# A change to a kernel

A Trainium2 kernel in Tile. Each change is traced through the code before it is run; then its result is given, and at the end why.

## The inputs

From the reference program:

~~~python
D_MODEL = 2048
BATCH = 1
SEQ = 256
DEPTH = 1
CHUNK = 64
Q_BLOCK = 128
EPS = 1e-6
NEG_INF = -1e30
MLA_HEADS = 16
MLA_Q_RANK = 768
MLA_KV_RANK = 512
MLA_NOPE = 128
MLA_ROPE = 64
MLA_V = 128
MLA_QK = MLA_NOPE + MLA_ROPE
ROPE_THETA = 10000.0
DIFF_HEADS = 8
DIFF_HEAD_DIM = 128
DIFF_V = 2 * DIFF_HEAD_DIM
N_BRANCH = 2
MLA_MIX = MLA_HEADS * MLA_V
DIFF_MIX = DIFF_HEADS * DIFF_V
D_FF = -(-8 * D_MODEL // (3 * 256)) * 256
IN_SIZES = (MLA_Q_RANK, MLA_KV_RANK, MLA_ROPE,
            DIFF_HEADS * 2 * DIFF_HEAD_DIM, DIFF_HEADS * 2 * DIFF_HEAD_DIM, DIFF_MIX,
            N_BRANCH * D_MODEL)
D_IN = sum(IN_SIZES)
kernel_name = "hybrid_mla_diffattn_gated_block"
_drawn_inputs = setup_inputs
def setup_inputs(seed: int = 0) -> dict:
    key = jax.random.key(seed)
    ks = jax.random.split(key, 24)
    def w(k, shape, fan_in):
        return jax.random.normal(k, shape, jnp.float32) * (fan_in ** -0.5)
    def gain(k, shape):
        return 1.0 + 0.02 * jax.random.normal(k, shape, jnp.float32)
    L = DEPTH
    return {
        "x": jax.random.normal(ks[0], (BATCH, SEQ, D_MODEL), jnp.float32),
        "attn_norm_g": gain(ks[1], (L, D_MODEL)),
        "w_in": w(ks[2], (L, D_MODEL, D_IN), D_MODEL),
        "b_gate": 0.01 * jax.random.normal(ks[3], (L, N_BRANCH * D_MODEL), jnp.float32),
        "q_norm_g": gain(ks[4], (L, MLA_Q_RANK)),
        "w_uq": w(ks[5], (L, MLA_Q_RANK, MLA_HEADS * MLA_QK), MLA_Q_RANK),
        "kv_norm_g": gain(ks[6], (L, MLA_KV_RANK)),
        "w_ukv": w(ks[7], (L, MLA_KV_RANK, MLA_HEADS * (MLA_NOPE + MLA_V)), MLA_KV_RANK),
        "lambda_q1": 0.1 * jax.random.normal(ks[8], (L, DIFF_HEAD_DIM), jnp.float32),
        "lambda_k1": 0.1 * jax.random.normal(ks[9], (L, DIFF_HEAD_DIM), jnp.float32),
        "lambda_q2": 0.1 * jax.random.normal(ks[10], (L, DIFF_HEAD_DIM), jnp.float32),
        "lambda_k2": 0.1 * jax.random.normal(ks[11], (L, DIFF_HEAD_DIM), jnp.float32),
        "diff_norm_g": gain(ks[12], (L, DIFF_V)),
        "w_mla_proj": w(ks[13], (L, MLA_MIX, D_MODEL), MLA_MIX),
        "w_diff_proj": w(ks[14], (L, DIFF_MIX, D_MODEL), DIFF_MIX),
        "w_out": w(ks[15], (L, D_MODEL, D_MODEL), D_MODEL),
        "ffn_norm_g": gain(ks[16], (L, D_MODEL)),
        "w_ffn_gate": w(ks[17], (L, D_MODEL, D_FF), D_MODEL),
        "w_ffn_up": w(ks[18], (L, D_MODEL, D_FF), D_MODEL),
        "w_ffn_down": w(ks[19], (L, D_FF, D_MODEL), D_FF),
        "final_norm_g": gain(ks[20], (D_MODEL,)),
    }
def setup_inputs(seed=0):
    import zlib
    import numpy as np
    out = dict(_drawn_inputs(seed))
    spreads = {}
    factors = {'attn_norm_g': 3.394,
     'b_gate': 21.472,
     'q_norm_g': 8.0,
     'kv_norm_g': 8.0,
     'lambda_k1': 2.71,
     'diff_norm_g': 26.2,
     'ffn_norm_g': 13.033,
     'final_norm_g': 23.776}
    for name, (base, spread) in spreads.items():
        noise = np.random.default_rng([zlib.crc32(name.encode()), seed]).standard_normal(out[name].shape)
        drawn = base * np.exp(spread * noise) if base else spread * noise
        out[name] = __import__('jax').numpy.asarray(drawn.astype(out[name].dtype))
    for name, factor in factors.items():
        out[name] = (out[name] * factor).astype(out[name].dtype)
    return out
~~~

## The kernel

This version passes the check below.

~~~python
import math
from contextlib import ExitStack
import concourse.bass as bass
import concourse.tile as tile
from concourse import mybir
from concourse._compat import with_exitstack
F32 = mybir.dt.float32
F32R = mybir.dt.float32r
AF = mybir.ActivationFunctionType
ALU = mybir.AluOpType
AX = mybir.AxisListType
P = 128
S = 256
D = 2048
EPS = 1e-6
NEG = -1e30
QR, KVR, ROPE = 768, 512, 64
NH, NOPE, VD = 16, 128, 128
QK = NOPE + ROPE
DH, DD = 8, 128
DV = 2 * DD
LAMBDA_INIT = 0.8 - 0.6 * math.exp(-0.3 * 0)
O_DQ = QR + KVR + ROPE
O_DK = O_DQ + DH * 2 * DD
O_DV = O_DK + DH * 2 * DD
O_G = O_DV + DH * DV
G_END = 42
NF = 11
SEVEN = (0, 2, 4)
TWO = (0, 2)
C_ID, C_DIST, C_COS, C_SIN, C_END = 0, 128, 512, 640, 768
@with_exitstack
def hybrid_block(ctx: ExitStack, tc: tile.TileContext, x, xT, gains, w_lat, w_kr, w_dqk, w_dv, w_g0, w_g1, b_gate,
                 w_qn, w_qr, w_kn, w_v, lq1, lk1, lq2, lk2, diff_norm_g, w_mla, w_diff, w_out, w_gu, w_fd,
                 final_norm_g, consts, out):
    nc = tc.nc
    n_tile = [0]
    def nm(s):
        n_tile[0] += 1
        return f"{s}_{n_tile[0]}"
    const = ctx.enter_context(tc.tile_pool(name="const", bufs=1))
    up = ctx.enter_context(tc.tile_pool(name="up", bufs=1))
    st = ctx.enter_context(tc.tile_pool(name="st", bufs=1))
    dram = ctx.enter_context(tc.tile_pool(name="dram", bufs=1, space=bass.MemoryType.DRAM))
    wp = ctx.enter_context(tc.tile_pool(name="wp", bufs=1))
    ps = ctx.enter_context(tc.tile_pool(name="ps", bufs=1, space=bass.MemoryType.PSUM))
    top = []
    def next_pool():
        if top:
            top.pop().close()
        top.append(ExitStack())
        ctx.push(top[-1])
        return top[-1].enter_context(tc.tile_pool(name=nm("top"), bufs=1, reuse_waits="tile"))
    def lt(dt=F32, shape=(P, 2, S)):
        return up.tile(list(shape), dt, tag="L", name=nm("L"), bufs=48)
    def sc(shape=(P, 512), dt=F32):
        return up.tile(list(shape), dt, tag="s", name=nm("s"), bufs=8)
    def nt(shape=(P, 512), dt=F32):
        return up.tile(list(shape), dt, tag="n", name=nm("n"), bufs=4)
    def stat(n=2):
        return st.tile([P, n], F32, tag="stat", name=nm("stat"), bufs=24, padded_shape=[P, 8])
    def mmps():
        return ps.tile([P, 512], F32, tag="mm", name=nm("mm"), bufs=4)
    def trps(shape=(P, 2, S)):
        return ps.tile(list(shape), F32, tag="ps", name=nm("ps"), bufs=4)
    def vt():
        return pool.tile([P, 4, VD], F32R, tag="v", name=nm("v"), bufs=6)
    mhalf = const.tile([P, 8], F32, name="mhalf")
    nc.gpsimd.memset(mhalf, -0.5)
    first = const.tile([P, 8], F32, name="first")
    nc.scalar.copy(first, mhalf)
    gT = const.tile([P, G_END], F32, name="gT")
    nc.scalar.dma_start(out=gT, in_=gains)
    def split(src, hi, lo, scale=None):
        if scale is None:
            nc.scalar.copy(hi, src)
            nc.vector.tensor_tensor(out=lo, in0=src, in1=hi.bitcast(F32), op=ALU.subtract)
        else:
            nc.scalar.activation(out=hi, in_=src, func=AF.Copy, scale=scale)
            nc.vector.scalar_tensor_tensor(out=lo, in0=src, scalar=scale, in1=hi.bitcast(F32),
                                           op0=ALU.mult, op1=ALU.subtract)
    def transpose_split(blocks, alloc, scales=None):
        res = []
        for j0 in range(0, len(blocks), 2):
            pair = blocks[j0:j0 + 2]
            tp = trps()
            hi, lo = alloc(F32R), alloc(F32R)
            for j, blk in enumerate(pair):
                for h in range(2):
                    nc.tensor.transpose(tp[:, j, h * P:(h + 1) * P], blk[h], ident)
            n = len(pair)
            if scales is None:
                split(tp[:, :n], hi[:, :n], lo[:, :n])
            else:
                for j in range(n):
                    split(tp[:, j], hi[:, j], lo[:, j], scales[j0 + j])
            res += [(hi[:, j], lo[:, j]) for j in range(n)]
        return res
    def halves(t):
        return t[:, 0], t[:, 1], t.rearrange("p a b -> p (a b)")
    def transpose_halves(blocks, scales):
        res = []
        for j0 in range(0, len(blocks), 2):
            tp = trps()
            for j, blk in enumerate(blocks[j0:j0 + 2]):
                for h in range(2):
                    nc.tensor.transpose(tp[:, j, h * P:(h + 1) * P], blk[h], ident)
                res.append(halves(lt(F32R)))
                split(tp[:, j], res[-1][0], res[-1][1], scales[j0 + j])
        return res
    def weights(w, c, g0=0, ng=None, cut=None, alloc=None):
        m, n = w.shape[3:]
        cut = cut or m
        full = [P, 1024 // n, n] if n == 256 else [P, 2, 512]
        res = []
        for g in range(g0, g0 + (ng or w.shape[1])):
            raw = wp.tile([P, m, n], F32, tag="raw", name=nm("raw"), bufs=6, padded_shape=full)
            if alloc is None:
                for i in range(0, m, cut):
                    nc.sync.dma_start(out=raw[:, i:i + cut], in_=w[c, g, :, i:i + cut])
                whi = wp.tile([P, m, n], F32R, tag="w", name=nm("whi"), bufs=8, padded_shape=full)
                wlo = wp.tile([P, m, n], F32R, tag="w", name=nm("wlo"), bufs=8, padded_shape=full)
            else:
                nc.sync.dma_start(out=raw, in_=w[c, g])
            for i in range(0, m, cut):
                if alloc is None:
                    hi, lo = whi[:, i:i + cut], wlo[:, i:i + cut]
                else:
                    hi, lo = alloc(F32R, (P, cut, n)), alloc(F32R, (P, cut, n))
                split(raw[:, i:i + cut], hi, lo)
                res += [(hi[:, j], lo[:, j]) for j in range(cut)]
        return res
    side = []
    def advance(n):
        for _ in range(n):
            while side:
                try:
                    next(side[0])
                    break
                except StopIteration:
                    side.pop(0)
    def finish():
        while side:
            advance(1)
    def mm3(o, l, r, start, stop):
        nc.tensor.matmul(o, lhsT=l[0], rhs=r[0], start=start, stop=False)
        nc.tensor.matmul(o, lhsT=l[0], rhs=r[1], start=False, stop=False)
        nc.tensor.matmul(o, lhsT=l[1], rhs=r[0], start=False, stop=stop)
    def project(aT, w, c, ws=None, nk=None, rate=1, **kw):
        o = [mmps()[:, :w.shape[4]] for _ in range(2)]
        nk = nk or len(aT)
        ws = ws or weights(w, c, **kw)
        for k in range(nk):
            for h in range(2):
                hs = slice(h * P, (h + 1) * P)
                mm3(o[h], (aT[k][0][:, hs], aT[k][1][:, hs]), ws[k], k == 0, k == nk - 1)
            if k % 2:
                advance(rate)
        return o
    def project_t(aT, w, c, rate=1):
        nb = w.shape[4] // P
        o = [mmps() for _ in range(nb)]
        ws = weights(w, c)
        for k, (ah, _, a) in enumerate(aT):
            for b in range(nb):
                bs = slice(b * P, (b + 1) * P)
                nc.tensor.matmul(o[b], lhsT=ws[k][0][:, bs], rhs=a, start=k == 0, stop=False)
                nc.tensor.matmul(o[b][:, :S], lhsT=ws[k][1][:, bs], rhs=ah, start=False, stop=k == len(aT) - 1)
            if k % 4 == 3:
                advance(rate)
        return o
    def summed(o, by=None):
        t = nt((P, 2, S))
        for b in range(2):
            nc.scalar.copy(t[:, b], o[b][:, S:])
            nc.vector.tensor_add(t[:, b], t[:, b], o[b][:, :S])
        if by is not None:
            nc.vector.tensor_mul(t, t, by.unsqueeze(1).broadcast_to([P, 2, S]))
        return t
    def blocks_split(o, by=None, alloc=lt):
        t = summed(o, by)
        hi, lo = alloc(F32R), alloc(F32R)
        split(t, hi, lo)
        return [(hi[:, b], lo[:, b]) for b in range(2)]
    def across(r, name):
        t = nt((P, 2, P))
        for h in range(2):
            nc.vector.tensor_copy(t[:, h], r[:, h:h + 1].broadcast_to([P, P]))
        tp = trps((P, 2, P))
        for h in range(2):
            nc.tensor.transpose(tp[:, h], t[:, h], ident)
        row = const.tile([P, S], F32, name=name)
        nc.vector.tensor_copy(row, tp.rearrange("p a b -> p (a b)"))
        return row
    def rstd_of(total, n):
        m = total.shape[1]
        a, r = stat(m), stat(m)
        nc.gpsimd.tensor_scalar(out=a, in0=total, scalar1=1.0 / n, scalar2=EPS, op0=ALU.mult, op1=ALU.add)
        nc.gpsimd.tensor_tensor(out=r, in0=a, in1=mhalf[:, :m], op=ALU.pow)
        return r
    def square_sum(src, acc):
        junk = sc(shape=src.shape)
        nc.vector.scalar_tensor_tensor(out=junk, in0=src, scalar=1.0, in1=src, op0=ALU.mult, op1=ALU.mult,
                                       accum_out=acc)
    def evac(src, dst, scale):
        if scale is None:
            nc.scalar.copy(dst, src)
        else:
            nc.scalar.activation(out=dst, in_=src, func=AF.Copy, scale=scale)
    def load(src):
        raw = wp.tile([P, 2, 512], F32, tag="raw", name=nm("raw"), bufs=6)
        nc.sync.dma_start(out=raw, in_=src)
        return raw
    def two():
        return wp.tile([P, 2, 512], F32R, tag="w", name=nm("w"), bufs=8)
    def extra(dt=F32R):
        return pool.tile([P, 2, 512], dt, tag="t", name=nm("t"), bufs=5)
    def parts_of(src, alloc):
        hi, lo = alloc(), alloc()
        split(src, hi, lo)
        return [(hi[:, j], lo[:, j]) for j in range(2)]
    def plain_weights(src):
        return [w for m in (0, 2) for w in parts_of(load(src[:, m:m + 2]), two)]
    def seven_weights(src):
        a, b = load(src[:, 0:2]), load(src[:, 2:4])
        t13, t24 = extra(F32), extra(F32)
        nc.vector.tensor_tensor(out=t13, in0=a, in1=b[:, 0:1].broadcast_to([P, 2, 512]), op=ALU.add)
        nc.gpsimd.tensor_tensor(out=t24[:, 0], in0=t13[:, 0], in1=a[:, 1], op=ALU.add)
        nc.gpsimd.tensor_tensor(out=t24[:, 1], in0=t24[:, 0], in1=b[:, 1], op=ALU.add)
        w = {}
        w[1], w[3] = parts_of(a, extra)
        b21 = extra()
        split(b[:, 1], b21[:, 0], b21[:, 1])
        w[2] = b21[:, 0], b21[:, 1]
        w[5], w[7] = parts_of(t13, two)
        w[6], w[4] = parts_of(t24, two)
        return w
    def part_of(a, h):
        hs = slice(h * P, (h + 1) * P)
        return a[0][:, hs], a[1][:, hs]
    def sums_of(a, alloc=lt):
        t = sc((P, 4, P))
        nc.vector.tensor_tensor(out=t[:, 0:2], in0=a[:, 0:2], in1=a[:, 1::2], op=ALU.subtract)
        nc.vector.tensor_tensor(out=t[:, 2], in0=t[:, 1], in1=a[:, 0], op=ALU.subtract)
        nc.vector.tensor_tensor(out=t[:, 3], in0=a[:, 2], in1=t[:, 2], op=ALU.add)
        hi, lo = alloc(F32R, (P, 4, P)), alloc(F32R, (P, 4, P))
        split(t, hi, lo)
        return hi, lo
    def sums_of_psum(tp, gs=None, alloc=lt):
        a = sc((P, 4, P))
        for j in range(2):
            evac(tp[:, j], a[:, 2 * j:2 * j + 2].rearrange("p a b -> p (a b)"), gs and gs[j])
        return sums_of(a, alloc)
    def sums_of_parts(aT, p):
        a = sc((P, 4, P))
        for j in range(2):
            hi, lo = aT[2 * p + j][:2]
            nc.vector.tensor_tensor(out=a[:, 2 * j:2 * j + 2].rearrange("p a b -> p (a b)"), in0=hi.bitcast(F32),
                                    in1=lo.bitcast(F32), op=ALU.add)
        return sums_of(a)
    def product(aT, aS, w, seven, order=range(8), at=None, between=None, rate=0):
        q, outs = {}, (2, 3, 4, 8)
        end = [p for p in order if p in seven][-1] if seven else None
        base = ((None, None),) * 2
        for p in order:
            if p == at:
                between()
            if p in seven:
                ws = seven_weights(w[p])
                fresh = 1 not in q
                new = [i for i in (1, 5, 7, 6) + outs[:3] if i not in q]
                for i in new:
                    q[i] = mmps() if i in outs else trps((P, 512))
                s3, s1, s2, s4 = [(aS[p][0][:, j], aS[p][1][:, j]) for j in range(4)]
                a0, a1 = aT[2 * p], aT[2 * p + 1]
                ls = {1: part_of(a0, 0), 2: part_of(a1, 0), 3: s4, 4: part_of(a1, 1), 5: s1, 6: s2, 7: s3}
                for i in (1, 5, 7, 6, 2, 3, 4) if fresh else (1, 3, 2, 5, 7, 6, 4):
                    mm3(q[i], ls[i], ws[i], i in new, i not in outs and p == end)
                if p == end:
                    c1, v2, v3, d12, d22 = (sc() for _ in range(5))
                    nc.scalar.copy(c1, q[1])
                    nc.vector.tensor_tensor(out=v2, in0=c1, in1=q[6], op=ALU.add)
                    nc.vector.tensor_tensor(out=d12, in0=q[5], in1=v2, op=ALU.subtract)
                    nc.vector.tensor_tensor(out=v3, in0=q[7], in1=v2, op=ALU.add)
                    nc.vector.tensor_tensor(out=d22, in0=q[5], in1=v3, op=ALU.subtract)
                    base = ((c1, d12), (v3, d22))
            else:
                b11, b22, b12, b21 = plain_weights(w[p])
                for k, bs in ((2 * p, (b11, b12)), (2 * p + 1, (b21, b22))):
                    for h in range(2):
                        for i, b in zip(outs[2 * h:2 * h + 2], bs):
                            start = i not in q
                            if start:
                                q[i] = mmps()
                            mm3(q[i], part_of(aT[k], h), b, start, k == 2 * order[-1] + 1)
            advance(rate)
        return [[(base[h][v], q[outs[2 * h + v]]) for v in range(2)] for h in range(2)]
    def joined(t, q):
        if t is None:
            return q
        nc.vector.tensor_tensor(out=t, in0=t, in1=q, op=ALU.add)
        return t
    def transposed(f, seven=(), gs=None, p0=0, aS=None, alloc=lt):
        res = []
        for p, blks in enumerate(f, p0):
            tp = trps()
            for j in range(2):
                for h in range(2):
                    nc.tensor.transpose(tp[:, j, h * P:(h + 1) * P], blks[h][:, j * P:(j + 1) * P], ident)
            if p in seven:
                aS[p] = sums_of_psum(tp, gs and gs[2 * (p - p0):], alloc)
            if gs is None:
                hi, lo = lt(F32R), lt(F32R)
                split(tp, hi, lo)
                res += [(hi[:, j], lo[:, j]) for j in range(2)]
            else:
                for j in range(2):
                    res.append(halves(lt(F32R)))
                    split(tp[:, j], res[-1][0], res[-1][1], gs[2 * (p - p0) + j])
        return res
    def pairs_of(t):
        return [[t[h][v][:, j:j + 256] for h in range(2)] for v in range(len(t[0])) for j in (0, 256)]
    hT, ws0 = [], []
    xts = [sc(shape=(P, 2, S)) for _ in range(8)]
    for k in range(0, 16, 2):
        xt = xts[k // 2]
        m = 1 if k == 0 else 2
        for j in range(0, 2, m):
            nc.sync.dma_start(out=xt[:, j:j + m], in_=xT[:, k + j:k + j + m])
            if j == 0:
                ws0 += weights(w_dv, 0, k // 2, 1, cut=1 if k < 4 else 2)
        for j in range(2):
            hT.append(halves(lt(F32R)))
            split(xt[:, j], hT[-1][0], hT[-1][1], gT[:, k + j:k + j + 1])
    ident = const.tile([P, P], F32, name="ident")
    nc.sync.dma_start(out=ident, in_=consts[:, C_ID:C_DIST])
    tab = const.tile([P, C_END - C_DIST], F32, name="tab")
    nc.sync.dma_start(out=tab, in_=consts[:, C_DIST:C_END])
    dist = tab[:, 0:384]
    cosT = tab[:, C_COS - C_DIST:C_SIN - C_DIST].rearrange("p (h d) -> p h d", h=2)
    sinT = tab[:, C_SIN - C_DIST:C_END - C_DIST].rearrange("p (h d) -> p h d", h=2)
    gdb = const.tile([P, DV], F32, name="gdb")
    nc.sync.dma_start(out=gdb, in_=diff_norm_g[0:1, :].broadcast_to([P, DV]))
    nc.gpsimd.tensor_scalar(out=gdb, in0=gdb, scalar1=1.0 - LAMBDA_INIT, scalar2=None, op0=ALU.mult)
    lam2 = const.tile([P, 2], F32, name="lam2")
    for i, (a, b) in enumerate(((lq1, lk1), (lq2, lk2))):
        ta, tb = lt(shape=(P, DD)), lt(shape=(P, DD))
        nc.sync.dma_start(out=ta, in_=a[0:1, :].broadcast_to([P, DD]))
        nc.sync.dma_start(out=tb, in_=b[0:1, :].broadcast_to([P, DD]))
        junk = sc((P, DD))
        nc.vector.scalar_tensor_tensor(out=junk, in0=ta, scalar=1.0, in1=tb, op0=ALU.mult, op1=ALU.mult,
                                       accum_out=lam2[:, i:i + 1])
    lame = const.tile([P, 2], F32, name="lame")
    nc.scalar.activation(out=lame, in_=lam2, func=AF.Exp)
    nlam = const.tile([P, 1], F32, name="nlam")
    nc.vector.scalar_tensor_tensor(out=nlam, in0=lame[:, 1:2], scalar=-LAMBDA_INIT, in1=lame[:, 0:1],
                                   op0=ALU.add, op1=ALU.subtract)
    xss = const.tile([P, 8], F32, name="xss")
    rx = const.tile([P, 2], F32, name="rx")
    rxq = const.tile([P, 2], F32, name="rxq")
    def natural(o, n, scale, alloc=nt):
        t = [alloc(shape=(P, n)) for _ in range(2)]
        for h in range(2):
            evac(o[h], t[h], None if scale is None else scale[:, h:h + 1])
        return t
    def blocks_of(t, a, b):
        return [[t[h][:, j:j + P] for h in range(2)] for j in range(a, b, P)]
    def diff_attention(g, qT, kT, v):
        nmx, l = stat(8), stat(8)
        ds = pool.tile([P, 2, 384], F32, tag="ds", name=nm("ds"), bufs=2)
        for hd in range(2):
            nc.vector.tensor_scalar(out=ds[:, hd], in0=dist, scalar1=-(2.0 ** -(2 * g + hd + 1)), scalar2=None,
                                    op0=ALU.mult)
        t0 = sc((P, 4, P))
        s0 = trps((P, 4, P))
        for j in range(4):
            mm3(s0[:, j], [z[:, 0:P] for z in qT[j]], [z[:, 0:P] for z in kT[j]], True, True)
        for hd in range(2):
            nc.vector.scalar_tensor_tensor(
                out=t0[:, 2 * hd:2 * hd + 2], in0=s0[:, 2 * hd:2 * hd + 2], scalar=rxq[:, 0:1],
                in1=ds[:, hd:hd + 1, 0:P].broadcast_to([P, 2, P]), op0=ALU.mult, op1=ALU.add)
        nc.vector.tensor_reduce(out=nmx[:, 0:4], in_=t0, axis=AX.X, op=ALU.max, negate=True)
        for j in range(4):
            nc.scalar.activation(out=t0[:, j], in_=t0[:, j], func=AF.Exp, bias=nmx[:, j:j + 1],
                                 accum_out=l[:, j:j + 1])
        yield
        t1s = []
        for hd in range(2):
            s1 = trps()
            for m in range(2):
                j = 2 * hd + m
                mm3(s1[:, m], [z[:, P:2 * P] for z in qT[j]], kT[j], True, True)
            t1 = sc((P, 2, S))
            nc.vector.scalar_tensor_tensor(
                out=t1, in0=s1, scalar=rxq[:, 1:2], in1=ds[:, hd:hd + 1, P:].broadcast_to([P, 2, S]),
                op0=ALU.mult, op1=ALU.add)
            nc.vector.tensor_reduce(out=nmx[:, 4 + 2 * hd:6 + 2 * hd], in_=t1, axis=AX.X, op=ALU.max, negate=True)
            for m in range(2):
                j = 4 + 2 * hd + m
                nc.scalar.activation(out=t1[:, m], in_=t1[:, m], func=AF.Exp, bias=nmx[:, j:j + 1],
                                     accum_out=l[:, j:j + 1])
            t1s.append(t1)
            yield
        r = stat(8)
        nc.vector.reciprocal(r, l)
        rv = r.rearrange("p (a m) -> p a m", m=2)
        nc.vector.tensor_scalar(out=rv[:, :, 1], in0=rv[:, :, 1], scalar1=nlam, scalar2=None, op0=ALU.mult)
        for hd in range(2):
            for t, j in ((t0[:, 2 * hd:2 * hd + 2], 2 * hd), (t1s[hd], 4 + 2 * hd)):
                nc.vector.tensor_scalar(out=t[:, 1], in0=t[:, 1], scalar1=r[:, j + 1:j + 2], scalar2=None,
                                        op0=ALU.mult)
                nc.vector.scalar_tensor_tensor(out=t[:, 0], in0=t[:, 0], scalar=r[:, j:j + 1], in1=t[:, 1],
                                               op0=ALU.mult, op1=ALU.add)
            yield
            ap_ = trps((P, 3, P))
            nc.tensor.transpose(ap_[:, 0], t0[:, 2 * hd], ident)
            nc.tensor.transpose(ap_[:, 1], t1s[hd][:, 0, 0:P], ident)
            nc.tensor.transpose(ap_[:, 2], t1s[hd][:, 0, P:S], ident)
            ah, al = sc((P, 3, P), F32R), sc((P, 3, P), F32R)
            split(ap_, ah, al)
            yield
            ops = trps()
            vs = slice(hd * DV, (hd + 1) * DV)
            mm3(ops[:, 0], (ah[:, 0], al[:, 0]), [z[:, vs] for z in v[0]], True, True)
            mm3(ops[:, 1], (ah[:, 1], al[:, 1]), [z[:, vs] for z in v[0]], True, False)
            mm3(ops[:, 1], (ah[:, 2], al[:, 2]), [z[:, vs] for z in v[1]], False, True)
            oss = stat(2)
            y = sc((P, 2, DV))
            for h in range(2):
                nc.scalar.activation(out=y[:, h], in_=ops[:, h], func=AF.Square, accum_out=oss[:, h:h + 1])
            ro = rstd_of(oss, DV)
            yield
            for h in range(2):
                nc.vector.scalar_tensor_tensor(out=y[:, h], in0=ops[:, h], scalar=ro[:, h:h + 1], in1=gdb,
                                               op0=ALU.mult, op1=ALU.mult)
            yield
            ydT.extend(transpose_split([[y[:, h, j * P:(j + 1) * P] for h in range(2)] for j in range(2)], lt))
            yield
    def x_norm():
        for c in range(4):
            t = wp.tile([P, 2, 512], F32, tag="raw", name=nm("x"), bufs=6, padded_shape=[P, 2, 512])
            nc.sync.dma_start(out=t, in_=x[0, :, c * 512:(c + 1) * 512].rearrange("(h p) n -> p h n", p=P))
            yield
            for h in range(2):
                square_sum(t[:, h], xss[:, 4 * h + c:4 * h + c + 1])
            yield
        xs = stat(2)
        nc.vector.tensor_reduce(out=xs, in_=xss.rearrange("p (h c) -> p h c", h=2), axis=AX.X, op=ALU.add)
        r = rstd_of(xs, D)
        nc.gpsimd.tensor_copy(rx, r)
        nc.gpsimd.tensor_scalar(out=rxq, in0=r, scalar1=DD ** -0.5, scalar2=None, op0=ALU.mult)
    ydT = []
    pool = next_pool()
    for g in range(4):
        if g == 0:
            vo = project(hT, w_dv, 0, ws0)
            side.append(x_norm())
        qT = [z for hd in range(2) for z in blocks_split(project_t(hT, w_dqk, 2 * g + hd))]
        if g == 0:
            finish()
            rxb = across(rx, "rxb")
        kT = [z for hd in range(2) for z in blocks_split(project_t(hT, w_dqk, DH + 2 * g + hd), rxb)]
        if g:
            vo = project(hT, w_dv, g)
        v = []
        for h in range(2):
            hi, lo = lt(F32R, (P, 512)), lt(F32R, (P, 512))
            split(vo[h], hi, lo, rx[:, h:h + 1])
            v.append((hi, lo))
        side.append(diff_attention(g, qT, kT, v))
    n0 = natural(project(hT, w_lat, 0), 512, rx, lt)
    n1 = natural(project(hT, w_lat, 1), 512, rx, lt)
    n2 = natural(project(hT, w_kr, 0), 320, rx, lt)
    lss = const.tile([P, 8], F32, name="lss")
    for h in range(2):
        square_sum(n0[h], lss[:, 4 * h:4 * h + 1])
        square_sum(n1[h][:, 0:256], lss[:, 4 * h + 1:4 * h + 2])
        square_sum(n1[h][:, 256:512], lss[:, 4 * h + 2:4 * h + 3])
        square_sum(n2[h][:, 0:256], lss[:, 4 * h + 3:4 * h + 4])
    ls = stat(4)
    nc.vector.tensor_reduce(out=ls, in_=lss.rearrange("p (a c) -> p a c", c=2), axis=AX.X, op=ALU.add)
    lsv = ls.rearrange("p (h a) -> p h a", h=2)
    rq = const.tile([P, 2], F32, name="rq")
    rkv = const.tile([P, 2], F32, name="rkv")
    lq = stat(2)
    nc.gpsimd.tensor_copy(lq, lsv[:, :, 0])
    nc.gpsimd.tensor_scalar(out=rq, in0=rstd_of(lq, QR), scalar1=QK ** -0.5, scalar2=None, op0=ALU.mult)
    lkv = stat(2)
    nc.gpsimd.tensor_copy(lkv, lsv[:, :, 1])
    nc.gpsimd.tensor_copy(rkv, rstd_of(lkv, KVR))
    for h in range(2):
        for t, r in ((n0[h], rq), (n1[h][:, 0:256], rq), (n1[h][:, 256:512], rkv), (n2[h][:, 0:256], rkv)):
            nc.vector.tensor_scalar(out=t, in0=t, scalar1=r[:, h:h + 1], scalar2=None, op0=ALU.mult)
    finish()
    cqT = transpose_halves(blocks_of(n0, 0, 512) + blocks_of(n1, 0, 256),
                          [gT[:, 32 + j:33 + j] for j in range(6)])
    ckvT = transpose_halves(blocks_of(n1, 256, 512) + blocks_of(n2, 0, 256),
                           [gT[:, 38 + j:39 + j] for j in range(4)])
    kr = const.tile([P, 2, ROPE], F32, name="kr")
    for h in range(2):
        k_in = n2[h][:, 256:320]
        ksn = sc((P, ROPE))
        nc.vector.tensor_mul(kr[:, h], k_in, cosT[:, h])
        nc.vector.tensor_mul(ksn[:, 0:32], k_in[:, 32:64], sinT[:, h, 0:32])
        nc.vector.tensor_mul(ksn[:, 32:64], k_in[:, 0:32], sinT[:, h, 32:64])
        nc.vector.tensor_add(kr[:, h], kr[:, h], ksn)
    def gate(br, w, c):
        n = w.shape[4]
        g0 = br * D + c * n
        b = nt((P, n))
        nc.sync.dma_start(out=b, in_=b_gate[0:1, g0:g0 + n].broadcast_to([P, n]))
        o = project(hT, w, c, rate=2)
        z = [nt((P, n)) for _ in range(2)]
        for h in range(2):
            nc.vector.scalar_tensor_tensor(out=z[h], in0=o[h], scalar=rx[:, h:h + 1], in1=b, op0=ALU.mult, op1=ALU.add)
            nc.scalar.activation(out=z[h], in_=z[h], func=AF.Sigmoid)
        return z
    pool = next_pool()
    hS = {}
    g1 = [dram.tile([P, 2, 512], F32, name=f"g1_{c}") for c in range(4)]
    t1 = [dram.tile([P, 2, 512], F32, name=f"t1_{c}") for c in range(4)]
    for cc in range(2):
        b = []
        for v in range(2):
            b.append(nt())
            n0 = D + 512 * (2 * cc + v)
            nc.sync.dma_start(out=b[v], in_=b_gate[0:1, n0:n0 + 512].broadcast_to([P, 512]))
        if cc:
            o = product(hT, hS, w_g1[cc], SEVEN)
        else:
            o = product(hT, None, w_g1[cc], (), at=4,
                        between=lambda: hS.update((p, sums_of_parts(hT, p)) for p in SEVEN))
        for h in range(2):
            for v in range(2):
                t = o[h][v][0] or sc()
                nc.vector.scalar_tensor_tensor(out=t, in0=joined(*o[h][v]), scalar=rx[:, h:h + 1], in1=b[v],
                                               op0=ALU.mult, op1=ALU.add)
                nc.scalar.activation(out=t, in_=t, func=AF.Sigmoid)
                nc.sync.dma_start(out=g1[2 * cc + v][:, h], in_=t)
    ydS = {p: sums_of_parts(ydT, p) for p in TWO}
    for cc in range(2):
        if cc:
            o = product(ydT, ydS, w_diff[cc], SEVEN)
        else:
            o = product(ydT, ydS, w_diff[cc], TWO, at=6,
                        between=lambda: ydS.update({SEVEN[2]: sums_of_parts(ydT, SEVEN[2])}))
        for h in range(2):
            for v in range(2):
                t, q = o[h][v]
                z = nt()
                nc.sync.dma_start(out=z, in_=g1[2 * cc + v][:, h])
                nc.vector.tensor_tensor(out=t, in0=t, in1=q, op=ALU.add)
                nc.vector.tensor_tensor(out=t, in0=t, in1=z, op=ALU.mult)
                nc.sync.dma_start(out=t1[2 * cc + v][:, h], in_=t)
    g0 = [dram.tile([P, 2, 512], F32, name=f"g0_{c}") for c in range(4)]
    def latent_attention(qT, qrT, kT, v):
        nmx, l, r = stat(4), stat(4), stat(4)
        s0, s1 = trps((P, 2, P)), trps()
        for s, h, n in ((s0, 0, P), (s1, 1, S)):
            hs = slice(h * P, (h + 1) * P)
            for a in range(2):
                mm3(s[:, a], [z[:, hs] for z in qT[a]], [z[:, 0:n] for z in kT[a]], True, False)
                for i in range(2):
                    nc.tensor.matmul(s[:, a], lhsT=qrT[:, a, hs], rhs=krT[:, i, 0:n], start=False, stop=i == 1)
            nc.vector.memset(s[0:64, :, n - 64:n], NEG)
            yield
            nc.vector.tensor_reduce(out=nmx[:, 2 * h:2 * h + 2], in_=s, axis=AX.X, op=ALU.max, negate=True)
        yield
        p0, p1 = sc((P, 2, P)), sc((P, 2, S))
        for s, p_, h in ((s0, p0, 0), (s1, p1, 1)):
            for a in range(2):
                j = 2 * h + a
                nc.scalar.activation(out=p_[:, a], in_=s[:, a], func=AF.Exp, bias=nmx[:, j:j + 1],
                                     accum_out=l[:, j:j + 1])
        yield
        nc.vector.reciprocal(r, l)
        for p_, h in ((p0, 0), (p1, 1)):
            for a in range(2):
                j = 2 * h + a
                nc.vector.tensor_scalar(out=p_[:, a], in0=p_[:, a], scalar1=r[:, j:j + 1], scalar2=None, op0=ALU.mult)
        yield
        ops = trps()
        for a in range(2):
            pp = trps((P, 3, P))
            nc.tensor.transpose(pp[:, 0], p0[:, a], ident)
            nc.tensor.transpose(pp[:, 1], p1[:, a, 0:P], ident)
            nc.tensor.transpose(pp[:, 2], p1[:, a, P:S], ident)
            yield
            ph, pl = sc((P, 3 * P), F32R), sc((P, 3 * P), F32R)
            split(pp.rearrange("p a b -> p (a b)"), ph, pl)
            yield
            mm3(ops[:, a], [z[:, a] for z in v[0]], (ph[:, 0:S], pl[:, 0:S]), True, False)
            mm3(ops[:, a, P:S], [z[:, a] for z in v[1]], (ph[:, S:], pl[:, S:]), False, True)
        hi, lo = lt(F32R), lt(F32R)
        split(ops, hi, lo)
        ymT.extend((hi[:, a], lo[:, a]) for a in range(2))
        yield
    def rotary(o):
        z = {}
        t = natural(o, 512, None, lt)
        for h in range(2):
            n = t[h].rearrange("p (a d) -> p a d", a=8)
            cb = cosT[:, h].unsqueeze(1).broadcast_to([P, 8, ROPE])
            sb = sinT[:, h].unsqueeze(1).broadcast_to([P, 8, ROPE])
            qs = sc((P, 8, ROPE))
            nc.vector.tensor_mul(qs[:, :, 0:32], n[:, :, 32:64], sb[:, :, 0:32])
            nc.vector.tensor_mul(qs[:, :, 32:64], n[:, :, 0:32], sb[:, :, 32:64])
            nc.vector.tensor_mul(n, n, cb)
            nc.vector.tensor_add(n, n, qs)
            for i in range(2):
                z[i, h] = lt(F32R, (P, 4, 2, ROPE))
                split(n[:, 4 * i:4 * i + 4], z[i, h][:, :, 0], z[i, h][:, :, 1])
        res = []
        for g in range(4):
            tp = trps()
            for j in range(2):
                for h in range(2):
                    nc.tensor.transpose(tp[:, j, h * P:(h + 1) * P],
                                        z[g // 2, h][:, g % 2 * 2 + j].rearrange("p a b -> p (a b)").bitcast(F32), ident)
            res.append(lt(F32R))
            nc.scalar.copy(res[-1], tp)
        return res
    pool = next_pool()
    ymT, qrT = [], []
    krn = lt(shape=(P, 2, 2, ROPE))
    for v in range(2):
        nc.scalar.copy(krn[:, :, v], kr)
    tp = trps((P, S))
    for h in range(2):
        nc.tensor.transpose(tp[:, h * P:(h + 1) * P], krn[:, h].rearrange("p a b -> p (a b)"), ident)
    krT = pool.tile([P, 2, S], F32R, tag="kr", name="krT", bufs=1)
    nc.scalar.copy(krT[:, 0], tp)
    nc.vector.memset(krT[ROPE:, 1].bitcast(F32), 0.0)
    nc.vector.tensor_tensor(out=krT[0:ROPE, 1], in0=tp[0:ROPE], in1=krT[0:ROPE, 0].bitcast(F32), op=ALU.subtract)
    def qt(dt):
        return pool.tile([P, 2, S], dt, tag="q", name=nm("q"), bufs=4)
    for g in range(0, 8, 2):
        if g % 4 == 0:
            qrT += rotary(project(cqT, w_qr, g // 4))
        qk = [(blocks_split(project_t(cqT, w_qn, i, rate=2), alloc=qt),
               blocks_split(project_t(ckvT, w_kn, i, rate=2))) for i in (g, g + 1)]
        v = []
        for o in project(ckvT, w_v, g // 2):
            v.append((vt(), vt()))
            split(o.rearrange("p (a d) -> p a d", a=4), *v[-1])
        for i in range(2):
            side.append(latent_attention(qk[i][0], qrT[g + i], qk[i][1],
                                         [[z[:, 2 * i:2 * i + 2] for z in v[h]] for h in range(2)]))
        z = gate(0, w_g0, g // 2)
        for h in range(2):
            nc.sync.dma_start(out=g0[g // 2][:, h], in_=z[h])
    pool = next_pool()
    ymS, mT, mS, m = {}, [], {}, None
    def m_behind():
        mT.extend(transposed(pairs_of(m), TWO, None, len(mT) // 2, mS))
    for cc in range(2):
        z, t = [[[alloc(shape=(P, 512)) for _ in range(2)] for _ in range(2)] for alloc in (nt, lt)]
        for h in range(2):
            for v in range(2):
                nc.sync.dma_start(out=z[h][v], in_=g0[2 * cc + v][:, h])
                nc.sync.dma_start(out=t[h][v], in_=t1[2 * cc + v][:, h])
        if cc == 0:
            o = product(ymT, None, w_mla[cc], (), at=5, rate=4,
                        between=lambda: ymS.update((p, sums_of_parts(ymT, p)) for p in TWO))
        else:
            o = product(ymT, ymS, w_mla[cc], TWO, (0, 2, 1, 3, 4, 5, 6, 7), 5, m_behind)
        for h in range(2):
            for v in range(2):
                u = o[h][v][0] or sc()
                nc.vector.tensor_tensor(out=u, in0=joined(*o[h][v]), in1=z[h][v], op=ALU.mult)
                nc.vector.tensor_tensor(out=t[h][v], in0=t[h][v], in1=u, op=ALU.add)
        m = t
    x2, h2T, h2S = [[] for _ in range(4)], [], {}
    x2ss = const.tile([P, 8], F32, name="x2ss")
    g2 = [gT[:, 16 + j:17 + j] for j in range(16)]
    y = None
    def x_behind():
        p = len(h2T) // 2
        h2T.extend(transposed(pairs_of(y), SEVEN, g2[2 * p:], p, h2S))
    for cc in range(2):
        xr = [[lt(shape=(P, 512)) for _ in range(2)] for _ in range(2)]
        for h in range(2):
            for v in range(2):
                n0 = 512 * (2 * cc + v)
                nc.sync.dma_start(out=xr[h][v], in_=x[0, h * P:(h + 1) * P, n0:n0 + 512])
        o = product(mT, mS, w_out[cc], TWO, (0, 2, 1, 3, 4, 5, 6, 7), 5 if cc else 3, x_behind if cc else m_behind)
        for h in range(2):
            for v in range(2):
                for u in o[h][v]:
                    nc.vector.tensor_tensor(out=xr[h][v], in0=xr[h][v], in1=u, op=ALU.add)
                c = 2 * cc + v
                junk = sc()
                nc.scalar.activation(out=junk, in_=xr[h][v], func=AF.Square, accum_out=x2ss[:, 4 * h + c:4 * h + c + 1])
                x2[c].append(xr[h][v])
        y = xr
    x2s = stat(2)
    nc.vector.tensor_reduce(out=x2s, in_=x2ss.rearrange("p (h c) -> p h c", h=2), axis=AX.X, op=ALU.add)
    r2 = const.tile([P, 2], F32, name="r2")
    nc.gpsimd.tensor_copy(r2, rstd_of(x2s, D))
    def hidden(c, order, seven, at, between):
        f = []
        for h, ((g_, gq), (u_, uq)) in enumerate(product(h2T, h2S, w_gu[c], seven, order, at, between)):
            sg = nt()
            nc.vector.tensor_tensor(out=sg, in0=g_, in1=gq, op=ALU.add)
            nc.vector.tensor_tensor(out=u_, in0=u_, in1=uq, op=ALU.add)
            nc.scalar.activation(out=sg, in_=sg, func=AF.Silu, scale=r2[:, h:h + 1])
            nc.vector.scalar_tensor_tensor(out=sg, in0=u_, scalar=r2[:, h:h + 1], in1=sg, op0=ALU.mult, op1=ALU.mult)
            f.append([sg])
        return f
    fss = const.tile([P, 8], F32, name="fss")
    parts = ((0, 4), (4, 8), (8, 11))
    for i, (a, b) in enumerate(parts):
        fT, fS, f = [], {}, None
        n = 2 * (b - a)
        last = i == len(parts) - 1
        def fs(dt, shape):
            return pool.tile(list(shape), dt, tag="fs", name=nm("fs"), bufs=2)
        def behind():
            if f:
                fT.extend(transposed(pairs_of(f), TWO, None, len(fT) // 2, fS, fs if fT else lt))
        for c in range(a, b):
            if c == 0:
                f = hidden(c, (0, 2, 1, 3, 4, 5, 6, 7), TWO, 3, x_behind)
            else:
                f = hidden(c, range(8), SEVEN, 6, behind)
        if last:
            for c in range(4):
                gf = lt(shape=(P, 512))
                nc.gpsimd.dma_start(out=gf, in_=final_norm_g[512 * c:512 * c + 512].unsqueeze(0).broadcast_to([P, 512]))
                nc.gpsimd.tensor_scalar(out=gf, in0=gf, scalar1=math.sqrt(D), scalar2=None, op0=ALU.mult)
                x2[c].append(gf)
        for cc in range(1 if last else 2):
            o = product(fT, fS, w_fd[cc, 2 * a:2 * b], TWO, range(n), None if cc else n // 2, behind)
            for h in range(2):
                for v, (t, q) in enumerate(o[h]):
                    x2t = x2[2 * cc + v][h]
                    nc.vector.tensor_tensor(out=x2t, in0=x2t, in1=t, op=ALU.add)
                    nc.vector.tensor_tensor(out=x2t, in0=x2t, in1=q, op=ALU.add)
    o = [mmps() for _ in range(2)]
    for p in range(n):
        ws = parts_of(load(w_fd[1, 2 * a + p][:, 0::3]), two)
        for j in range(2):
            k = 2 * p + j
            for h in range(2):
                mm3(o[h], part_of(fT[k], h), ws[j], k == 0, k == 2 * n - 1)
    for h in range(2):
        nc.vector.tensor_add(x2[2][h], x2[2][h], o[h])
    for c in range(3):
        for h in range(2):
            junk = sc()
            nc.scalar.activation(out=junk, in_=x2[c][h], func=AF.Square, accum_out=fss[:, 4 * h + c:4 * h + c + 1])
            nc.vector.tensor_mul(x2[c][h], x2[c][h], x2[c][2])
    rest = const.tile([P, 2], F32, name="rest")
    for h in range(2):
        s3 = stat(1)
        nc.vector.tensor_reduce(out=s3, in_=fss[:, 4 * h:4 * h + 3], axis=AX.X, op=ALU.add)
        nc.gpsimd.tensor_scalar(out=rest[:, h:h + 1], in0=s3, scalar1=D * EPS, scalar2=None, op0=ALU.add)
    ws = []
    for p in range(n):
        raw = load(w_fd[1, 2 * a + p][:, 1:3])
        for j in (1, 0):
            ws.append((lt(F32R, (P, 512)), lt(F32R, (P, 512))))
            split(raw[:, j], ws[-1][0], ws[-1][1])
    for h in range(2):
        hs = slice(h * P, (h + 1) * P)
        z, y = x2[3][h], lt(shape=(P, 512))
        m = 512 >> h
        for q in range(0, 512, m):
            o = mmps()[:, :m]
            for k, f in enumerate(fT):
                mm3(o, (f[0][:, hs], f[1][:, hs]), [t[:, q:q + m] for t in ws[k]], k == 0, k == len(fT) - 1)
            zq = z[:, q:q + m]
            nc.vector.tensor_add(zq, zq, o)
            junk = nt()
            part = stat(1)
            nc.scalar.activation(out=junk[:, :m], in_=zq, func=AF.Square, accum_out=part)
            nc.vector.tensor_mul(y[:, q:q + m], zq, x2[3][2][:, q:q + m])
            if q + m < 512:
                nc.gpsimd.tensor_tensor(out=rest[:, h:h + 1], in0=rest[:, h:h + 1], in1=part, op=ALU.add)
        rf = stat(1)
        nc.gpsimd.tensor_scalar(out=rf, in0=part, scalar1=rest[:, h:h + 1], scalar2=None, op0=ALU.add)
        nc.gpsimd.tensor_tensor(out=rf, in0=rf, in1=mhalf[:, :1], op=ALU.pow)
        low, high = [wp.tile([P, 2, 512], F32, tag="raw", name=nm("y"), bufs=6) for _ in range(2)]
        nc.scalar.activation(out=high[:, 0], in_=x2[2][h], func=AF.Copy, scale=rf)
        for t, z in ((low[:, 0], x2[0][h]), (low[:, 1], x2[1][h]), (high[:, 1], y)):
            nc.vector.tensor_scalar(out=t, in0=z, scalar1=rf, scalar2=None, op0=ALU.mult)
        nc.sync.dma_start(out=out[0, h * P:(h + 1) * P, 0:1024], in_=low.rearrange("p a b -> p (a b)"))
        nc.scalar.dma_start(out=out[0, h * P:(h + 1) * P, 1024:2048], in_=high.rearrange("p a b -> p (a b)"))
_INS = ["x", "xT", "gains", "w_lat", "w_kr", "w_dqk", "w_dv", "w_g0", "w_g1", "b_gate", "w_qn", "w_qr", "w_kn", "w_v",
        "lambda_q1", "lambda_k1", "lambda_q2", "lambda_k2", "diff_norm_g", "w_mla", "w_diff", "w_out", "w_gu",
        "w_fd", "final_norm_g", "consts"]
def _constants():
    import numpy as np
    t = np.zeros((P, C_END), np.float32)
    t[:, C_ID:C_DIST] = np.eye(P)
    pos = np.arange(S)
    far = np.where(pos[None, :] // 64 <= pos[:, None] // 64, np.abs(pos[:, None] - pos[None, :]), 1e33)
    t[:, C_DIST:C_DIST + P] = far[:P, :P]
    t[:, C_DIST + P:C_COS] = far[P:]
    inv = (10000.0 ** (-np.arange(0, ROPE, 2, dtype=np.float32) / np.float32(ROPE))).astype(np.float32)
    ang = (pos.astype(np.float32)[:, None] * inv[None, :]).astype(np.float64)
    cos, sin = np.cos(ang), np.sin(ang)
    for h in range(2):
        hs = slice(h * P, (h + 1) * P)
        t[:, C_COS + h * ROPE:C_COS + (h + 1) * ROPE] = np.concatenate([cos[hs], cos[hs]], 1)
        t[:, C_SIN + h * ROPE:C_SIN + (h + 1) * ROPE] = np.concatenate([-sin[hs], sin[hs]], 1)
    return t
def _tiles(w, n):
    m = 2 if n != 256 else (3 if w.shape[0] == QR else 4)
    return w.reshape(w.shape[0] // (m * P), m, P, w.shape[1] // n, n).transpose(3, 0, 2, 1, 4)
def _blocks(w):
    import numpy as np
    k, n = w.shape
    w = w.reshape(k // (2 * P), 2, P, n // 1024, 2, 512).transpose(3, 0, 1, 4, 2, 5)
    return np.stack([w[:, :, i, j] for i, j in ((0, 0), (1, 1), (0, 1), (1, 0))], axis=3)
def _arrays(inputs):
    import numpy as np
    a = {n: np.asarray(v) for n, v in inputs.items()}
    a["xT"] = a["x"][0].T.reshape(D // P, P, S).transpose(1, 0, 2)
    a["gains"] = np.concatenate([a[n][0].reshape(-1, P).T for n in
                                 ("attn_norm_g", "ffn_norm_g", "q_norm_g", "kv_norm_g")], axis=1)
    w = a["w_in"][0]
    a["w_lat"], a["w_kr"] = _tiles(w[:, :1024], 512), _tiles(w[:, 1024:O_DQ], 320)
    a["w_dqk"], a["w_dv"] = _tiles(w[:, O_DQ:O_DV], 256), _tiles(w[:, O_DV:O_G], 512)
    a["w_g0"], a["w_g1"] = _tiles(w[:, O_G:O_G + D], 512), _blocks(w[:, O_G + D:])
    w = a["w_uq"][0].reshape(QR, NH, QK)
    a["w_qn"] = _tiles(w[:, :, :NOPE].reshape(QR, -1), 256)
    a["w_qr"] = _tiles(w[:, :, NOPE:].reshape(QR, -1), 512)
    w = a["w_ukv"][0].reshape(KVR, NH, NOPE + VD)
    a["w_kn"] = _tiles(w[:, :, :NOPE].reshape(KVR, -1), 256)
    a["w_v"] = _tiles(w[:, :, NOPE:].reshape(KVR, -1), 512)
    for n, src in (("w_mla", "w_mla_proj"), ("w_diff", "w_diff_proj"), ("w_out", "w_out")):
        a[n] = _blocks(a[src][0])
    wg, wu = (a[n][0].reshape(D // (2 * P), 2, P, NF, 512).transpose(3, 0, 1, 2, 4)
              for n in ("w_ffn_gate", "w_ffn_up"))
    a["w_gu"] = np.stack([wg[:, :, 0], wu[:, :, 1], wu[:, :, 0], wg[:, :, 1]], axis=3)
    a["w_fd"] = _blocks(a["w_ffn_down"][0])
    a["consts"] = _constants()
    return [(n, np.ascontiguousarray(a[n])) for n in _INS]
def kernel(**inputs):
    import concourse.bacc as bacc
    from concourse.bass_utils import run_bass_kernel_spmd
    nc = bacc.Bacc("TRN2", target_bir_lowering=False, num_devices=1)
    arrays, args = {}, []
    for name, a in _arrays(inputs):
        arrays[f"in_{name}_dram"] = a
        args.append(nc.dram_tensor(f"in_{name}_dram", a.shape, mybir.dt.from_np(a.dtype), kind="ExternalInput").ap())
    args.append(nc.dram_tensor("out_dram", (1, S, D), F32, kind="ExternalOutput").ap())
    with tile.TileContext(nc, schedule_with_timeline_sim=True) as tc:
        hybrid_block(tc, *args)
    r = run_bass_kernel_spmd(nc, [arrays], core_ids=[0])
    return r.results[0]["out_dram"]
~~~

## The check

Each version is built for the chip and then run in the instruction-level simulator with its race detector on. The run must end, and the outputs must be finite and agree with the reference within bounds. A version can fail by a data race, a semaphore race, a deadlock, NaN or inf, wrong values, a read of memory that it has not written, or a refusal by the build. The simulator fills memory that was never written with NaN and refuses most reads of bytes that still belong to an earlier tile. Tile gives a tile its slot at its first write; tiles of one tag take their slots in the order in which the code first writes them, while other ready work may be reordered; a deadlock over slots is found when the kernel is built.

## Change 1, to the kernel above

~~~diff
--- before.py
+++ after.py
@@ -28,6 +28,7 @@
 NF = 11
 SEVEN = (0, 2, 4)
 TWO = (0, 2)
+FOUR = (0, 2, 4, 6)
 C_ID, C_DIST, C_COS, C_SIN, C_END = 0, 128, 512, 640, 768
 @with_exitstack
 def hybrid_block(ctx: ExitStack, tc: tile.TileContext, x, xT, gains, w_lat, w_kr, w_dqk, w_dv, w_g0, w_g1, b_gate,
@@ -676,7 +677,7 @@
     y = None
     def x_behind():
         p = len(h2T) // 2
-        h2T.extend(transposed(pairs_of(y), SEVEN, g2[2 * p:], p, h2S))
+        h2T.extend(transposed(pairs_of(y), FOUR, g2[2 * p:], p, h2S))
     for cc in range(2):
         xr = [[lt(shape=(P, 512)) for _ in range(2)] for _ in range(2)]
         for h in range(2):
@@ -722,7 +723,7 @@
             if c == 0:
                 f = hidden(c, (0, 2, 1, 3, 4, 5, 6, 7), TWO, 3, x_behind)
             else:
-                f = hidden(c, range(8), SEVEN, 6, behind)
+                f = hidden(c, range(8), FOUR, 7, behind)
         if last:
             for c in range(4):
                 gf = lt(shape=(P, 512))
~~~

### Trace

1. The hunks in order.
 - `FOUR = (0, 2, 4, 6)` is a new module constant.
 - `x_behind` passes `FOUR` to `transposed`, so `h2S` gains a key 6. That touches tag "L" through the default `alloc=lt`, and tag "s" through `sums_of_psum`.
 - `hidden(c, range(8), FOUR, 7, behind)` makes pair 6 a seven-product pair for c >= 1 and moves `behind` from p == 6 to p == 7. That touches tags "ps", "mm", "t", "w" and "s".

2. Is every `aS[p]` written before it is read? `x_behind` first runs in the `w_out` cc=1 product with p0=0, and its blocks give p = 0..3, so keys 0 and 2 are written. It runs again inside `hidden(0, ...)` with p0=4, giving p = 4..7 and keys 4 and 6. The gain slice for p=6 is `gs[2 * (p - p0):]`, which is `g2[12:15+1]`; `sums_of_psum` takes entries 0 and 1 of it, the gains of blocks 12 and 13. c=0 itself reads only `TWO`. The first read of `h2S[6]` is at c=1, after the write. Indices are sound.

3. PSUM in `product` with `FOUR`: at p=0, `new` is (1,5,7,6,2,3,4), so the four "ps" slots go to q1, q5, q7, q6 and three "mm" slots to q2, q3, q4. p=1 adds q8, the fourth "mm". `end` is now 6, so `stop` for the inner four falls at p=6, where `c1, v2, v3, d12, d22` evacuate them. Would `behind` need a "ps" slot while all four are held? It runs at p == 7, after that evacuation. The outs receive their stop at `k == 2 * order[-1] + 1`, k=15, in plain pair 7. Moving `at` to 7 is what keeps this legal.

4. Tags "t", "w" and "s". `seven_weights` takes five "t" tiles (t13, t24, two for `a`, b21) against bufs=5, and four "w" against 8; one more pair repeats that cycle once the matmuls of the previous pair finish. In "s", c1, d12, v3, d22 stay live across `behind`, which adds two (`a` and `t`): six of eight. These hold. The seven-product for pair 6 uses the same block algebra as pairs 0, 2, 4, since `w_gu` is stacked alike for every p.

5. Does tag "L" have room for the extra pair? `lt` has `bufs=48`. Live tiles during the first FFN part, a=0, b=4:
 - `x2`: two `cc` trips of four `xr` tiles, 8, all needed until the end.
 - `h2T`: with gains, one `halves(lt(F32R))` per block, 16, read up to c=10.
 - `h2S`: hi and lo per key; formerly 3 keys, 6; now 4 keys, 8, also read up to c=10.
 - `fT`: gains are None, so `hi, lo = lt(F32R), lt(F32R)` per pair; eight pairs, 16.
 - `fS[0]`: `fs if fT else lt` picks `lt` on the first call, 2. `fS[2]` comes from tag "fs".
 Before the change: 8+16+6+16+2 = 48, exactly the slots. After it: 50.

6. When is 50 reached? `behind` runs at c=1, 2, 3 with the f of c=0, 1, 2, giving 12 `fT` tiles and 2 `fS` tiles: 8+16+8+12+2 = 46. The fourth call is in the down product, cc=0, with n=8 and `at` = 4. It makes pairs 6 and 7, four new tiles. Pair 6 takes slots 47 and 48. Pair 7's hi and lo find none.

7. Can any of the 48 be released first? The pair 0..6 tiles of `fT` and `fS[0]` are read again by the cc=1 product. That product needs the four "mm" slots, held by cc=0 until its p=7 matmuls stop, and those matmuls read `fT[14]` and `fT[15]`, which are pair 7. `h2T` and `h2S` are read by `hidden` at c=4..10, whose accumulators are first written later in the same tag order. `x2[0]` and `x2[1]` wait on the cc=0 result, and every `x2` tile has readers at the tail. Older tiles such as `mT` and `mS` are finished and are not in the count. So pair 7's write waits for a release that itself waits on pair 7: a closed cycle that reordering cannot open, since tiles of one tag are first written in code order.

8. Earlier: in `w_out` cc=1, `mT` 16, `mS` 4, `xr` 8, first half of `h2T` 8, `h2S` 4 make 40, so nothing blocks there; the phases before it are unchanged. The third part has only six pairs, and its `h2` tiles are finished before its last `behind`.

9. Weighing: indices, banks and flags close, and no race or bad value appears. The one fault is the slot count of tag "L", 50 against 48 in the first part's down projection, certain on every schedule. The forecast is that the build finds a slot deadlock.

Verdict before the run: it deadlocks (chance of passing: 4 in 100).

### Result

The version deadlocked.

~~~text
DeadlockException: Deadlock detected!
Tile L_2286_10526 (needed by I-10528, InstTensorCopy from kernel.py::77) is waiting for a slot of tag 'L' of pool 'up' (bufs=48); all of that tag's slots are held by L_1674_7993, L_1675_7994, L_1676_7995, L_1677_7996, L_1765_8377, L_1766_8378, L_1767_8379, L_1768_8380, L_1825_8613, L_1826_8614, L_1827_8617, L_1828_8620, L_1830_8628, L_1831_8631, L_1835_8646, L_1836_8647, L_1837_8650, L_1838_8653, L_1840_8661, L_1841_8664, L_1911_8956, L_1912_8957, L_1913_8960, L_1914_8963, L_1916_8971, L_1917_8974, L_1921_8989, L_1922_8990, L_1923_8993, L_1924_8996, L_1926_9004, L_1927_9007, L_2038_9518, L_203 [cut]
Tile mm_2327_10710 (needed by I-10725, InstMatmult from kernel.py::147) is waiting for a slot of tag 'mm' of pool 'ps' (bufs=4); all of that tag's slots are held by mm_2250_10360, mm_2251_10361, mm_2252_10362, mm_2259_10405.
Tile ps_2326_10709 (needed by I-10722, InstMatmult from kernel.py::147) is waiting for a slot of tag 'ps' of pool 'ps' (bufs=4); all of that tag's slots are held by ps_2285_10521, ps_2323_10706, ps_2324_10707, ps_2325_10708.
Tile w_2334_10742 (needed by I-10744, InstTensorCopy from kernel.py::77) is waiting for a slot of tag 'w' of pool 'wp' (bufs=8); all of that tag's slots are held by w_2307_10640, w_2308_10641, w_2310_10646, w_2311_10647, w_2321_10702, w_2322_10703, w_2331_10736, w_2332_10737.
Tile t_2341_10780 (needed by I-10782, InstTensorCopy from kernel.py::77) is waiting for a slot of tag 't' of pool 'top_1495' (bufs=5); all of that tag's slots are held by t_2316_10691, t_2317_10692, t_2318_10695, t_2339_10775, t_2340_10776.
Tile raw_2362_10868 (needed by I-10869, InstDMACopy from kernel.py::213) is waiting for a slot of tag 'raw' of pool 'wp' (bufs=6); all of that tag's slots are held by raw_2333_10740, raw_2337_10771, raw_2338_10773, raw_2353_10826, raw_2356_10832, raw_2359_10862.
If the tiles on a line above must be live at the same time, raise bufs= for their tag or give some of them another tag.
[cut]
~~~

## Trying a fix

Steps 5 to 7 found this: `L_2286` is pair 7's hi, copied at line 77, with all 48 slots held (list cut); `mm_2250` to `mm_2259` are cc=0's accumulators. Two slots are missing. `fS[0]` can leave "L" after cc=0 reads it, then be rebuilt in "fs" for cc=1.

~~~diff
--- before.py
+++ after.py
@@ -253,5 +253,5 @@
             evac(tp[:, j], a[:, 2 * j:2 * j + 2].rearrange("p a b -> p (a b)"), gs and gs[j])
         return sums_of(a, alloc)
-    def sums_of_parts(aT, p):
+    def sums_of_parts(aT, p, alloc=lt):
         a = sc((P, 4, P))
         for j in range(2):
@@ -259,5 +259,5 @@
             nc.vector.tensor_tensor(out=a[:, 2 * j:2 * j + 2].rearrange("p a b -> p (a b)"), in0=hi.bitcast(F32),
                                     in1=lo.bitcast(F32), op=ALU.add)
-        return sums_of(a)
+        return sums_of(a, alloc)
     def product(aT, aS, w, seven, order=range(8), at=None, between=None, rate=0):
         q, outs = {}, (2, 3, 4, 8)
@@ -732,5 +732,9 @@
                 x2[c].append(gf)
         for cc in range(1 if last else 2):
-            o = product(fT, fS, w_fd[cc, 2 * a:2 * b], TWO, range(n), None if cc else n // 2, behind)
+            if cc:
+                o = product(fT, fS, w_fd[cc, 2 * a:2 * b], TWO, (2, 1, 0) + tuple(range(3, n)), 0,
+                            lambda: fS.update({0: sums_of_parts(fT, 0, fs)}))
+            else:
+                o = product(fT, fS, w_fd[cc, 2 * a:2 * b], TWO, range(n), n // 2, behind)
             for h in range(2):
                 for v, (t, q) in enumerate(o[h]):
~~~

Pair 7 can now reuse the two slots of `fS[0]` once cc=0's pair 0 is multiplied, so the peak is 8+16+8+16 = 48, in part two as well. In cc=1 pair 2 runs first and frees "fs" for the rebuilt sums, and pair 7 still ends the order. No space is added. The risks are the exact fit at 48 and the slightly rerounded sums from hi plus lo, a form used elsewhere. Chance of passing: 87 in 100.

The patched version passed the check.

The run confirms that 48 slots now suffice and that the outputs stay within bounds with the rebuilt sums, though not how large the rerounding of the sums is; nothing was run on a chip. The patch cures the fault and keeps all of change 1. It gives up an overlap, since the "fs" rebuild waits for pair 2's matmuls in cc=1, and it adds a second computation of the sums. The loop covers part two, so no other place needs mending.

## Why change 1 failed

The deciding rule is one slot for each live tile of a tag, and a slot returns only after its tile's last use. It comes from the kernel's pools and the message. Before the change the phase used exactly the 48 slots of `lt`, with `h2S` at three keys. That exact fit protected these lines, and a fourth key held through c=10 broke it.

On a chip. The build stops while the instructions are being ordered, so no program exists and nothing reaches a chip.

The trace in hindsight. Steps 5 to 7 decided it, and they hold: 50 tiles against 48. The recount agrees, as do 46 before the fourth `behind`, 48 before the change, and 40 at the `w_out` peak. The result bears out the tag-order argument of step 7. Its point that cc=1 reads `fS[0]` again names the lifetime that the patched version shortens.

To carry over. When a change adds a key to a dictionary of tiles held across a long phase, recount every tile of that tag live where the phase holds the most of them against its `bufs`, especially where the passing kernel already uses every slot.
